# A change to a kernel

A Trainium2 kernel in Tile. Each change is traced through the code before it is run; then its result is given, and at the end why.

## The inputs

From the reference program:

~~~python
D_MODEL = 1024
BATCH = 1
SEQ = 256
DEPTH = 2
N_MIXERS = 2
N_A_LAYERS = (DEPTH + 1) // 2
N_B_LAYERS = DEPTH // 2
HGRN_EXPAND = 128
HGRN_HEADS = D_MODEL // HGRN_EXPAND
HGRN_FDIM = HGRN_HEADS * HGRN_EXPAND
HGRN_IDIM = D_MODEL // HGRN_HEADS
HGRN_CHUNK = 64
ATTN_HEADS = 8
ATTN_HEAD_DIM = D_MODEL // ATTN_HEADS
MOBA_BLOCK = 256
MOBA_TOPK = 3
MOBA_QCHUNK = 32
REL_BUCKETS = 32
REL_MAX_DISTANCE = 1024
D_FF = -(-(8 * D_MODEL) // (3 * 256)) * 256
RMS_EPS = 1e-6
kernel_name = "hgrn2_moba_interleaved_hybrid"
_drawn_inputs = setup_inputs
def setup_inputs(seed: int = 0) -> dict:
    key = jax.random.key(seed)
    ks = jax.random.split(key, 14)
    nrm = lambda k, shape, fan_in: jax.random.normal(k, shape, jnp.float32) * (fan_in ** -0.5)
    gain = lambda k, shape: 1.0 + 0.02 * jax.random.normal(k, shape, jnp.float32)
    return {
        "x": jax.random.normal(ks[0], (BATCH, SEQ, D_MODEL), jnp.float32),
        "norm_mix": gain(ks[1], (DEPTH, D_MODEL)),
        "norm_ffn": gain(ks[2], (DEPTH, D_MODEL)),
        "hgrn_w_in": nrm(ks[3], (N_A_LAYERS, D_MODEL, 2 * HGRN_FDIM + 2 * D_MODEL), D_MODEL),
        "hgrn_lb_logits": 1.0 + 0.1 * jax.random.normal(ks[4], (N_A_LAYERS + 1, HGRN_FDIM), jnp.float32),
        "hgrn_out_norm": gain(ks[5], (N_A_LAYERS, D_MODEL)),
        "hgrn_w_out": nrm(ks[6], (N_A_LAYERS, D_MODEL, D_MODEL), D_MODEL),
        "moba_w_in": nrm(ks[7], (N_B_LAYERS, D_MODEL, 3 * D_MODEL), D_MODEL),
        "moba_w_out": nrm(ks[8], (N_B_LAYERS, D_MODEL, D_MODEL), D_MODEL),
        "rel_bias_table": 0.5 * jax.random.normal(ks[9], (REL_BUCKETS, ATTN_HEADS), jnp.float32),
        "ffn_w13": nrm(ks[10], (DEPTH, D_MODEL, 2 * D_FF), D_MODEL),
        "ffn_w2": nrm(ks[11], (DEPTH, D_FF, D_MODEL), D_FF),
        "final_norm": gain(ks[12], (D_MODEL,)),
    }
def setup_inputs(seed=0):
    import zlib
    import numpy as np
    out = dict(_drawn_inputs(seed))
    spreads = {}
    factors = {'norm_mix': 3.82,
     'norm_ffn': 2.915,
     'hgrn_lb_logits': 6.041,
     'hgrn_out_norm': 4.554,
     'final_norm': 2.883}
    for name, (base, spread) in spreads.items():
        noise = np.random.default_rng([zlib.crc32(name.encode()), seed]).standard_normal(out[name].shape)
        drawn = base * np.exp(spread * noise) if base else spread * noise
        out[name] = __import__('jax').numpy.asarray(drawn.astype(out[name].dtype))
    for name, factor in factors.items():
        out[name] = (out[name] * factor).astype(out[name].dtype)
    return out
~~~

## The kernel

This version passes the check below. Parts that the changes do not touch are left out, as marked.

~~~python
from contextlib import ExitStack
import concourse.bass as bass
import concourse.tile as tile
from concourse import mybir
from concourse._compat import with_exitstack
from concourse.masks import make_identity
FT = mybir.dt.float32
FR = mybir.dt.float32r
I32 = mybir.dt.int32
U8 = mybir.dt.uint8
AF = mybir.ActivationFunctionType
OP = mybir.AluOpType
P = 128
S = 256
D = 1024
DFF = 2816
NH = 8
KT = D // P
FTN = DFF // P
EPS = 1e-6
SCALE = float(P) ** -0.5
MASKED = -1.0e30
MAGIC = 0x5F3759DF
CHUNK = 1024
SUB = 1024
FIRST = (512, 512, 512, 512)
LEVELS = (2, 4, 8, 16)
JOINT = {4: 20, 8: 24, 16: 32, 32: 48, 64: 0}
EVEN = slice(56, 56 + P)
NOH = 640
BUCKET_STARTS = tuple(range(17)) + (21, 27, 35, 46, 59, 77, 99, 128, 166, 216)
def quad(layer, k):
    return [("ffn_w2", layer, k + a, 512 * b, 512) for a, b in ((0, 1), (1, 0), (1, 1), (0, 0))]
def weight_plan():
    plan = []
    def token_major(name, c0):
        for k in range(KT - 2):
            for nh in range(2):
                plan.append((name, 0, k, c0 + 512 * nh, 512))
        for nh in range(2):
            for k in (KT - 2, KT - 1):
                plan.append((name, 0, k, c0 + 512 * nh, 512))
    def column(name, layer, c0, ks=range(KT)):
        for k in ks:
            plan.append((name, layer, k, c0, P))
    def rows(name, layer, k):
        for j in range(KT):
            plan.append((name, layer, k, P * j, P))
    def last_rows(name, layer, nk):
        for j in range(KT):
            column(name, layer, P * j, (nk - 2, nk - 1))
    def all_rows(name):
        for k in range(KT - 2):
            rows(name, 0, k)
        last_rows(name, 0, KT)
# ... lines 56 to 85 left out
NCOLS = sum(p[4] for p in weight_plan())
NCHUNK = NCOLS // CHUNK
assert NCHUNK * CHUNK == NCOLS
class Buf:
    def __init__(self, ring):
        self.ring, self.tile, self.readers, self.writers, self.held = ring, None, [], [], False
    def __getitem__(self, i):
        return self.tile[i]
class Ring:
    def __init__(self, make, bufs):
        self.make, self.bufs, self.past = make, bufs, []
    def new(self, held=False):
        b = Buf(self)
        b.held = held
        return b
class Slots:
    def __init__(self, tiles):
        self.slots = [[t, None, True] for t in tiles]
    def new(self, held=False):
        b = Buf(self)
        b.held = held
        return b
    def first(self, order):
        best = None
        for s in self.slots:
            t = None if not s[2] else 0.0 if s[1] is None else order.done(s[1])
            if t is not None and (best is None or t < best[0]):
                best = t, s
        return best
    def take(self, b, order):
        s = self.first(order)[1]
        b.tile, s[1] = s[0], b
class Op:
    __slots__ = ("eng", "cost", "fn", "deps", "alloc", "due", "seq", "end", "nbytes", "early", "after")
class Order:
    LAT = 130.0
    WINDOW = 450.0
    EARLY = 1500.0
    def __init__(self):
        self.clock = {"V": 0.0, "A": 0.0, "G": 0.0, "S": 0.0}
        self.now = 0.0
        self.tile = 0.0
        self.dma = 0.0
        self.wait = {"V": [], "A": [], "G": [], "S": [], "T": []}
        self.seq = 0
    def op(self, eng, cost, fn, reads=(), writes=(), alloc=(), due=0.0, nbytes=0, early=None):
        o = Op()
        o.early = self.EARLY if early is None else early
        o.after = None
        o.eng, o.cost, o.fn, o.alloc, o.nbytes = eng, cost, fn, tuple(alloc), nbytes
        o.due, o.end, o.seq = self.tile + due, None, self.seq
        self.seq += 1
        deps = []
        for b in reads:
            deps += b.writers
        for b in writes:
            deps += b.readers
        o.deps = [d for d in dict.fromkeys(deps)]
        for b in reads:
            b.readers.append(o)
        for b in tuple(writes) + o.alloc:
            b.writers.append(o)
        self.wait[eng].append(o)
        return o
    def free_at(self, ring):
        if isinstance(ring, Slots):
            got = ring.first(self)
            return None if got is None else got[0]
        if len(ring.past) < ring.bufs:
            return 0.0
        return self.done(ring.past[-ring.bufs])
    def done(self, b):
        if b.held:
            return None
        t = 0.0
        for u in b.readers + b.writers:
            if u.end is None:
                return None
            t = max(t, u.end)
        return t
# ... lines 166 to 179 left out
    def emit(self, o, t):
# ... lines 181 to 191 left out
        for b in o.alloc:
            if isinstance(b.ring, Slots):
                b.ring.take(b, self)
                continue
            b.tile = b.ring.make()
            b.ring.past.append(b)
        o.fn()
    def pick(self, eng, limit):
        best = None
        for o in self.wait[eng]:
            if best is not None and (o.due, o.seq) > (best[0].due, best[0].seq):
                continue
            t = self.ready(o)
            if t is not None and t <= limit - (o.early if eng == "T" else 0.0):
                best = (o, t)
        return best
# ... lines 208 to 235 left out
        raise RuntimeError([(o.eng, o.due, o.fn) for w in self.wait.values() for o in w][:20])
    def written(self, *bufs):
        def cond():
            t = 0.0
            for b in bufs:
                if not b.writers:
                    return None
                for w in b.writers:
                    if w.end is None:
                        return None
                    t = max(t, w.end)
            return t + self.LAT
        self.need(cond)
    def main(self, cost, tiles=0.0):
        self.now += cost
        self.tile += tiles
    def flush(self):
        while any(self.wait.values()):
            self.pump()
            self.now += 25.0
def cv(n, fast=False):
    return ((n / 2 if fast else n) + 66) / 0.96
def ca(n, ptr=0):
    return n / 1.2 + 93 + 93 * ptr
def cg(n):
    return 150 + 2.1 * n
def ct(n):
    return 4 * max(n, P) / 2.4 + 3
MM = 109.2
@with_exitstack
def hybrid_trunk(ctx: ExitStack, tc: tile.TileContext, wts, xT, par, gfin, tab, onehot, masks, out):
    nc = tc.nc
    V, A, G, T = nc.vector, nc.scalar, nc.gpsimd, nc.tensor
    ctx.enter_context(tc.manual_schedule())
    sb = ctx.enter_context(tc.tile_pool(name="sb", bufs=1))
    ps = ctx.enter_context(tc.tile_pool(name="ps", bufs=4, space=bass.MemoryType.PSUM))
    dr = ctx.enter_context(tc.tile_pool(name="dr", bufs=1, space=bass.MemoryType.DRAM))
    od = Order()
    rings = {}
    def cut(b, off, *dims):
        t = b.tile if hasattr(b, "ring") else b
        return bass.AP(tensor=t.tensor, offset=t.offset + off, ap=[list(t.ap[0])] + [list(d) for d in dims])
    def ring(tag, shape, bufs, dt=FT):
        if tag not in rings:
            rings[tag] = Ring(lambda: sb.tile(shape, dt, name=tag, tag=tag, bufs=bufs), bufs)
        return rings[tag]
    def new(tag, shape, bufs=1, dt=FT, held=False):
        return ring(tag, shape, bufs, dt).new(held)
    def alias(tag, other, shape, dt=FT):
        o = rings[other]
        rings[tag] = Ring(lambda: sb.tile(shape, dt, name=tag, tag=other, bufs=o.bufs), o.bufs)
        rings[tag].past = o.past
    def lay_out():
        sb.tile([P, 96], FT, name="lead")
        for t in ("whi", "wlo"):
            ring(t, [P, SUB], NSUB, FR).make()
        sb.tile([P, 48], FT, name="gap")
        for k in range(KT):
            for part in "hl":
                ring(f"x{part}{k}", [P, S], 2, FR).make()
        for m in (1, 2, 4, 8, 16, 32, 64):
            for part in "qk":
                ring(f"{part}{m}", [P, S], 2).make()
    def fixed(tag, shape, dt=FT):
        b = new(tag, shape, 1, dt)
        b.tile = b.ring.make()
        return b
    for g in "AB":
        rings["ps" + g] = Ring(lambda g=g: ps.tile([P, 512], FT, name="ps" + g, tag=g, bufs=4), 4)
    def bank(g, held=False):
        return rings["ps" + g].new(held)
    def main_bank(g):
        b = bank(g, held=True)
        r = b.ring
        od.need(lambda: od.free_at(r))
        b.tile = r.make()
        r.past.append(b)
        return b
    class Mark:
        def __init__(self, end):
            self.end = end
    def wrote(b):
        b.writers = [Mark(od.now)]
    plan = weight_plan()
    RAW, NSUB = 6, 6
    lay_out()
    rings["raw"] = Slots([sb.tile([P, SUB], FT, name=f"raw{i}") for i in range(RAW)])
    wsum = sb.tile([P, SUB], FT, name="wsum")
# ... lines 324 to 335 left out
    def add_sub(kind, si, o, n, tiles):
        nonlocal at
        subs.append((kind, si, o, n, at))
        at += tiles
    for si, (_, n) in enumerate(segs):
# ... lines 341 to 344 left out
        elif si - 1 not in quads:
            for o in range(0, n, grain(si)):
                m = min(grain(si), n - o)
                add_sub("", si, o, m, m // P)
        if then:
# ... lines 350 to 357 left out
    def make_subs(upto):
        while ws["made"] < min(upto, len(subs)):
            i = ws["made"]
            kind, si, o, n, pos = subs[i]
# ... lines 362 to 387 left out
    def load(si, due):
        c0, m = segs[si]
        r = raws[si] = new("raw", [P, SUB], RAW)
        loads[si] = od.op("S", 60, lambda: nc.sync.dma_start(
            r[:, :m], wts[c0 // CHUNK, :, c0 % CHUNK:c0 % CHUNK + m]), alloc=[r], nbytes=m * 512, due=due)
    diffs, sums, splits = {}, {}, []
    def quad_sums(si, due):
# ... lines 395 to 403 left out
        halves = lambda t: t.rearrange("p (z c) -> p z c", z=2)
        od.op("V", cv(SUB), lambda: V.tensor_tensor(halves(t.tile), halves(a.tile), cut(b, 512, (-512, 2), (1, 512)),
                                                    op=OP.add), reads=[a, b], alloc=[t],
              due=due - 8 if quads[si] == FTN - 6 else due + 1)
# ... lines 408 to 415 left out
        def __init__(self, i, c, n):
            self.i, self.c, self.n = i, c, n
        @property
        def hi(self):
            od.written(hi_b[self.i])
            return hi_b[self.i][:, self.c:self.c + self.n]
        @property
        def lo(self):
            od.written(lo_b[self.i])
            return lo_b[self.i][:, self.c:self.c + self.n]
    keep = {"from": None}
    def piece(name, layer, k, c0, n):
        assert plan[ws["piece"]] == (name, layer, k, c0, n), (plan[ws["piece"]], (name, layer, k, c0, n))
        ws["piece"] += 1
        return sub_piece("", n)
    def sub_piece(kind, n):
        if ws["col"] == subs[ws["sub"]][3]:
            ws["sub"] += 1
            ws["col"] = 0
            if keep["from"] is None:
                free_subs(ws["sub"])
        i, c = ws["sub"], ws["col"]
        assert subs[i][0] == kind
        make_subs(i + NSUB + 4)
        ws["col"] += n
        return Piece(i, c, n)
    def free_subs(upto):
        for j in range(max(0, upto - 12), upto):
            if hi_b[j].held:
                hi_b[j].held = lo_b[j].held = False
                hi_b[j].readers.append(Mark(od.now))
                lo_b[j].readers.append(Mark(od.now))
    def mm(o, a, b, start=False, stop=False):
        T.matmul(o, a, b, start=start, stop=stop, skip_group_check=True)
    class X:
        def __init__(self, tag, k, bufs=2):
            self.h = new(f"{tag}h{k}", [P, S], bufs, FR, held=True)
            self.l = new(f"{tag}l{k}", [P, S], bufs, FR, held=True)
        @property
        def hi(self):
            od.written(self.h)
            return self.h.tile
        @property
        def lo(self):
            od.written(self.l)
            return self.l.tile
        def free(self):
            for b in (self.h, self.l):
                b.held = False
                b.readers.append(Mark(od.now))
    def mm_w(o, w, x, start=False, stop=False):
        mm(o, w.hi, x.hi, start=start)
        od.main(MM)
        mm(o, w.lo, x.hi)
        od.main(MM)
        mm(o, w.hi, x.lo, stop=stop)
        od.main(MM, 1)
        od.pump()
    def mm_x(o, x, w, tt, start=False, stop=False, cost=2 * MM, tiles=2.0):
        c = slice(tt * P, tt * P + P)
        mm(o, x.hi[:, c], w.hi, start=start)
        od.main(cost, tiles / 3)
        mm(o, x.hi[:, c], w.lo)
        od.main(cost, tiles / 3)
        od.pump()
        mm(o, x.lo[:, c], w.hi, stop=stop)
        od.main(cost, tiles / 3)
        od.pump()
    warm = sb.tile([P, 1], FT, name="warm")
    V.memset(warm, 0.0)
    A.activation(warm, warm, AF.Copy)
    ones128 = sb.tile([P, P], FT, name="ones128")
    V.memset(ones128, 1.0)
    ones = ones128[:, 0:1]
    mhalf = sb.tile([P, 2], FT, name="mhalf")
    V.memset(mhalf, -0.5)
    ident = sb.tile([P, P], FT, name="ident")
    make_identity(nc, ident)
    wb = main_bank("A")
    for _ in range(8):
        mm(wb[:, :P], ident, ident, start=True, stop=True)
    wb.held = False
    od.clock["A"] = 2900.0
# ... lines 499 to 501 left out
        def __init__(self, si):
            self.si = si
        @property
        def end(self):
            o = loads.get(self.si)
            return None if o is None or o.end is None else 0.0
    od.op("S", 60, lambda: A.dma_start(pv.tile, par), writes=[pv], nbytes=32768, due=-100)
    ahead = sb.tile([P, 4, 1], FT, name="ahead")
    od.op("S", 60, lambda: A.dma_start(ahead, wts[1:5, :, 0:1].rearrange("c p x -> p c x")), nbytes=2048, due=-99)
    hT = sb.tile([P, KT, S], FT, name="hT")
# ... lines 512 to 518 left out
    NMK = 2 * P + 64 * 2 * len(LEVELS)
    bt = new("bt", [P, NH * 3 * P])
    bt.tile = bt.ring.make()
    def inside(tag, c0, n, bufs, b=bt):
        turn = [0]
        def make():
            turn[0] += 1
            c = c0 + n * ((turn[0] - 1) % bufs)
            return b.tile[:, c:c + n]
        rings[tag] = Ring(make, bufs)
        return c0 + n * bufs
# ... lines 530 to 535 left out
    o = od.op("S", 60, lambda: nc.sync.dma_start(mk.tile, masks), writes=[mk], nbytes=NMK * P, due=65)
# ... lines 537 to 540 left out
    for z in (od.op("S", 60, lambda: nc.sync.dma_start(oh.tile, onehot), writes=[oh], nbytes=60000, due=100),
              od.op("S", 60, lambda: nc.sync.dma_start(tb[:32, :], tab), writes=[tb], nbytes=4000, due=100)):
        z.deps.append(Issued(13))
    gain = lambda i: pv[:, i, :]
    def split_x(x, k, g, due):
        hi, lo, h = x[k].h, x[k].l, hb[k]
        od.op("A", ca(S, 1), lambda: A.activation(hi.tile, hT[:, k, :], AF.Copy, scale=gain(g)[:, k:k + 1]),
              reads=[h, pv], alloc=[hi], due=due)
        od.op("V", 396, lambda: V.scalar_tensor_tensor(lo.tile, hT[:, k, :], gain(g)[:, k:k + 1], hi.tile.bitcast(FT),
                                                       op0=OP.mult, op1=OP.subtract),
              reads=[h, pv, hi], alloc=[lo], due=due + .1)
    class Stats:
        def __init__(self):
            self.acc = None
        def add(self, fn, n, bs, due):
            if self.acc is None:
                self.acc = a = new("sqacc", [P, 512], 2)
                od.op("A", ca(n), lambda: A.activation(a[:, :n], fn(), AF.Square), reads=bs, alloc=[a], due=due)
            else:
                a = self.acc
                s = new("sq", [P, 512], 2)
                od.op("A", ca(n), lambda: A.activation(s[:, :n], fn(), AF.Square), reads=bs, alloc=[s], due=due)
                od.op("V", cv(n), lambda: V.tensor_tensor(a[:, :n], a[:, :n], s[:, :n], op=OP.add),
                      reads=[s, a], writes=[a], due=due)
        def add_half(self, i, fn, bs, due):
            c = slice(i % 2 * S, i % 2 * S + S)
            if i % 2 == 0:
                self.part = new(*(("sqacc", [P, 512], 2) if self.acc is None else ("sq", [P, 512], 2)))
# ... lines 569 to 577 left out
        def finish(self, g, due, pow_cost=500):
# ... lines 579 to 582 left out
            def sums():
                for tt in range(2):
                    mm(b[:, tt:tt + 1], a[:, tt * P:tt * P + P], ones, start=(tt == 0), stop=True)
            od.op("T", 430, sums, reads=[a], alloc=[b], due=due, early=700.0)
            v = new("nv", [P, 2], 2)
# ... lines 588 to 592 left out
            def spread():
                for tt in range(2):
                    T.transpose(c[:, tt * P:tt * P + P], y[:, tt:tt + 1].to_broadcast([P, P]), ident)
# ... lines 596 to 626 left out
    def token_major(name, c0, x, g, evac, late, order=(("hi", "hi"), ("lo", "hi"), ("hi", "lo"))):
        banks = [[main_bank(g) for _ in range(2)] for _ in range(2)]
        for k in range(KT - 2):
            for nh in range(2):
                w = piece(name, 0, k, c0 + 512 * nh, 512)
                if k < late:
                    for of, part in order:
                        for tt in range(2):
                            mm(banks[nh][tt][:, :], getattr(x[k], of)[:, tt * P:tt * P + P], getattr(w, part),
                               start=(k == 0 and (of, part) == ("hi", "hi")))
                            od.main(2 * MM, 2 / 3)
                            od.pump()
                    continue
                for tt in range(2):
                    mm_x(banks[nh][tt][:, :], x[k], w, tt, start=(k == 0))
# ... lines 642 to 653 left out
    def feature_major(name, layer, c0, x, g):
        b = main_bank(g)
        for k in range(KT):
            mm_w(b[:, :S], piece(name, layer, k, c0, P), x[k], start=(k == 0), stop=(k == KT - 1))
        wrote(b)
        b.held = False
        return b
# ... lines 661 to 681 left out
    def scaled_x(k):
        f = new("xsf", [P, S], 3)
        hi, lo = xs[k].h, xs[k].l
        due = 72 + 1.5 * k
        od.op("V", 396, lambda: V.scalar_tensor_tensor(f.tile, hT[:, k, :], gain(0)[:, k:k + 1], st0.row.tile,
                                                       op0=OP.mult, op1=OP.mult), reads=[st0.row, hb[k]],
              alloc=[f], due=due)
        od.op("A", ca(S), lambda: A.activation(hi.tile, f.tile, AF.Copy), reads=[f], alloc=[hi], due=due)
        od.op("V", cv(S), lambda: V.tensor_tensor(lo.tile, f.tile, hi.tile.bitcast(FT), op=OP.subtract),
              reads=[f, hi], alloc=[lo], due=due)
# ... lines 692 to 696 left out
    def evac_i(nh, tt, b):
        od.op("A", ca(512, 1), lambda: A.activation(ii[:, tt, 512 * nh:512 * nh + 512], b[:, :], AF.Copy,
                                                    scale=st0.col[:, tt:tt + 1]),
              reads=[b, st0.col], writes=[ii], due=4)
# ... lines 701 to 708 left out
    def normed(h, b, due):
        if h:
            return b, lambda: b[:, :S]
        t = new("xsf", [P, S], 3)
        od.op("V", cv(S), lambda: V.tensor_tensor(t.tile, b[:, :S], st0.row.tile, op=OP.mult), reads=[b, st0.row],
              alloc=[t], due=due)
        return t, lambda: t.tile
    class Core:
        def __init__(self, h):
            self.h = h
            self.f = new("ff", [P, S], 2)
            self.so = new("so", [P, S], 3)
            self.Q = {m: new(f"q{m}", [P, S], 2) for m in (4, 8, 16, 32, 64)}
            self.even = new("q2", [P, S], 2)
            self.k1 = new("k1", [P, S], 2)
            self.K = {m: new(f"k{m}", [P, S], 2) for m in (2, 4, 8, 16, 32)}
            self.K[64], self.kk = new("k128", [P, P], 2), new("k64", [P, S], 2)
            self.tot = {1: self.f}
        def forget(self, b):
# ... lines 728 to 734 left out
            od.op("A", ca(P), lambda: A.activation(k1[:, :P].rearrange("p (a t) -> p a t", a=2), first(f, 1), AF.Identity,
                                                   scale=-1.0, bias=1.0), reads=[f], alloc=[k1], due=7)
            od.op("A", ca(P), lambda: A.activation(second(k2, 1), second(f, 1), AF.Identity, scale=-1.0, bias=1.0),
                  reads=[f], alloc=[k2], due=7)
            for m in (1, 2, 4, 8, 16, 32):
                a, t = self.tot[m], new(f"tot{2 * m}", [P, S // (2 * m)], 2)
                self.tot[2 * m] = t
                def prod(a=a, t=t):
                    v = a.tile.rearrange("p (b z) -> p b z", z=2)
                    G.tensor_tensor(t.tile, v[:, :, 0], v[:, :, 1], op=OP.mult)
                od.op("G", cg(S // (2 * m)), prod, reads=[a], alloc=[t], due=8)
        def query(self, b):
# ... lines 747 to 756 left out
            od.op("G", cg(P), lambda: G.tensor_tensor(
                ev[:, EVEN].rearrange("p (a t) -> p a t", a=2), cut(mov, P, (192, 2), (1, 64)),
                k1[:, :P].rearrange("p (a t) -> p a t", a=2), op=OP.mult), reads=[mov, k1], alloc=[ev], due=8)
            for n, m in enumerate((1, 2, 4, 8, 16, 32, 64)):
                self.step(m, 9 + 3 * n)
            self.scores(30)
        def gate(self, b):
            so = self.so
            b, src = normed(self.h, b, 12)
            od.op("A", ca(S), lambda: A.activation(so.tile, src(), AF.Sigmoid), reads=[b], alloc=[so], due=12)
        def step(self, m, due):
            Q, K, tot = self.Q, self.K, self.tot[m]
            if m < 64:
                k, kn = self.k1 if m == 1 else K[2], K[2]
                n = P // m
                bc = lambda z: cut(tot, z, (n + 1 - 2 * z, 2), (2, n // 2), (0, m))
                if m == 1:
                    q, pair = self.mov, self.tot[2]
                    od.op("V", cv(P), lambda: V.tensor_tensor(
                        cut(q, 0, (385, 2), (64, 2), (2, 32)), cut(q, P, (192, 2), (1, 2), (2, 32)),
                        cut(tot, 0, (P + 1, 2), (2, 2), (4, 32)), op=OP.mult), reads=[q, tot], writes=[q], due=due)
                    od.op("V", cv(P), lambda: V.tensor_tensor(
                        cut(q, 1, (383, 2), (64, 2), (2, 32)), cut(q, 192, (64, 2), (1, 2), (2, 32)),
                        cut(pair, 0, (64, 2), (1, 2), (2, 32)), op=OP.mult), reads=[q, pair], writes=[q], due=due)
                    od.op("V", cv(P), lambda: V.tensor_tensor(
                        first(kn, 1), k[:, :P].rearrange("p (a t) -> p a t", a=2), second(tot, 1), op=OP.mult),
                        reads=[k, tot], writes=[kn], due=due)
                    return
                elif m == 2:
                    q, qn = self.mov, Q[4]
                    of = lambda z: cut(q, 64 * z, (448 - P * z, 2), (2, 32), (1, 2))
                else:
                    q, qn = Q[m], Q[2 * m]
                    of = lambda z: (first, second)[z](q, m)
                od.op("V", cv(P), lambda: V.tensor_tensor(second(qn, m), of(1), bc(0), op=OP.mult), reads=[q, tot],
                      alloc=[qn], due=due)
                o = od.op("A", ca(P), lambda: A.activation(first(qn, m), of(0), AF.Copy), reads=[q], writes=[qn],
                          due=due + .1)
                o.deps.append(qn.writers[0])
                kk, kn = self.kk, K[2 * m]
                if m == 2:
                    od.op("V", cv(P), lambda: V.tensor_tensor(first(kk, m), first(k, m), bc(1), op=OP.mult),
                          reads=[k, tot], alloc=[kk], due=due)
                    o = od.op("A", ca(P), lambda: A.activation(second(kk, m), second(k, m), AF.Copy), reads=[k],
                              writes=[kk], due=due + .1)
                    o.deps.append(kk.writers[0])
                else:
                    od.op("V", cv(P), lambda: V.tensor_tensor(first(kk, m), first(kk, m), bc(1), op=OP.mult),
                          reads=[kk, tot], writes=[kk], due=due)
                od.op("A", ca(P), lambda: A.activation(
                    joint(kn, 2 * m).rearrange("p (b z i) -> p b z i", z=2, i=2 * m),
                    cut(kk, 0, (4 * m, 32 // m), (P + 2 * m, 2), (1, 2 * m)), AF.Copy), reads=[kk], alloc=[kn], due=due + .2)
                return
            self.q128 = q = new("q128", [P, P], 2)
            Q, k = Q[64], self.kk
            def last():
                A.activation(q[:, :64], Q[:, P:192], AF.Copy, scale=tot[:, 3:4])
                A.activation(q[:, 64:], Q[:, 192:], AF.Copy)
                A.activation(k[:, :64], k[:, :64], AF.Copy, scale=tot[:, 1:2])
            od.op("A", 3 * ca(64) + 186, last, reads=[Q, k, tot], writes=[k], alloc=[q], due=due)
        def scores(self, due):
            h, Q, K, mov = self.h, self.Q, self.K, self.mov
            pm = pms[h % 2]
            moff = {m: 2 * P + P * i for i, m in enumerate(LEVELS)}
            def take(m, src):
                d = ((2 * m, 64 // m), (1, m))
                V.copy_predicated(cut(pm, m, (S - m, 2), *d), cut(mk, moff[m], (64, 2), (m, 64 // m), (1, m)), src)
            def level(b, c, m):
                mm(b[:, c:c + P], joint(K[m], m), second(Q[m], m), start=True, stop=True)
            b0 = bank("A")
            ev = self.even
            def s0():
                for a, (c, to) in enumerate(((64, 64), (S, 192))):
                    mm(b0[:, to:to + P].rearrange("p (y x) -> p y x", y=2), K[2][:, a * P:a * P + P],
                       cut(mov, c, (P, 2), (1, 64)), start=True, stop=True)
            od.op("T", 2 * ct(P), s0, reads=[K[2], mov], alloc=[b0], due=due)
            def s0e():
                v = b0[:, :384].rearrange("p (a y x) -> p a y x", a=2, y=3)[:, :, 0:3:2]
                V.copy_predicated(pm[:, 0:3:2].rearrange("p a (x z) -> p a z x", z=2),
                                  mk[:, :2 * P].rearrange("p (a z x) -> p a z x", a=2, z=2), v)
            od.op("V", cv(P), lambda: take(2, cut(b0, 64, (192, 2), (2, 32), (1, 2))), reads=[b0, mk], writes=[pm], due=due)
            b, o1 = bank("A"), None
            for i, m in enumerate((4, 8, 16)):
                o = od.op("T", ct(P), lambda m=m, i=i: level(b, P * i, m), reads=[K[m], Q[m]], due=due,
                          **(dict(writes=[b]) if i else dict(alloc=[b])))
                o.deps += [o1] if i else []
                o1 = o
                od.op("V", cv(P), lambda m=m, i=i: take(m, cut(b, P * i, (64, 2), (m, 64 // m), (1, m))), reads=[b, mk],
                      writes=[pm], due=due)
            od.op("T", ct(P), lambda: mm(cut(b0, 0, (320, 2), (1, 64)), ones128, ev[:, EVEN].rearrange("p (a x) -> p a x", a=2),
                                         start=True, stop=True), reads=[ev], writes=[b0], due=due)
            od.op("V", cv(S), s0e, reads=[b0, mk], writes=[pm], due=due)
            b3, o1 = bank("A"), None
            for i, m in enumerate((32, 64)):
                o = od.op("T", ct(P), lambda m=m, i=i: level(b3, P * i, m), reads=[K[m], Q[m]], due=due,
                          **(dict(writes=[b3]) if i else dict(alloc=[b3])))
                o.deps += [o1] if i else []
                o1 = o
            o3 = od.op("T", ct(P), lambda: mm(b3[:, 2 * P:3 * P], self.kk[:, :P], self.q128.tile, start=True, stop=True),
                       reads=[self.kk, self.q128], writes=[b3], due=due)
            o3.deps.append(o1)
            def far():
                for r, n, a, t, c in ((0, 32, 0, 32, 0), (64, 32, 0, 96, 32), (32, 32, 2, 0, 64), (96, 32, 2, 64, 96),
                                      (0, 64, 0, 64, P), (64, 64, 2, 0, 192)):
                    A.activation(pm[r:r + n, a, t:t + n], b3[r:r + n, c:c + n], AF.Copy)
                A.activation(pm[:, 1, :], b3[:, 2 * P:3 * P], AF.Copy)
            od.op("A", 1500, far, reads=[b3], writes=[pm], due=due)
            b4 = bank("A")
            hs = slice(h * P, h * P + P)
            def values():
                mm(b4[:, :S], ii[:, 0, hs], pm[:, 0:2, :].rearrange("p a t -> p (a t)"), start=True)
                mm(b4[:, P:S], ii[:, 1, hs], pm[:, 2, :], stop=True)
            od.op("T", ct(S) + ct(P), values, reads=[ii, pm], alloc=[b4], due=due)
            self.b4 = b4
        def result(self):
            h, so, b4 = self.h, self.so, self.b4
            due = 30
            us[h] = X("x", h)
            hi, lo = us[h].h, us[h].l
            u = new("u", [P, S], 3)
            od.op("V", 396, lambda: V.scalar_tensor_tensor(u.tile, b4[:, :S], gain(4)[:, h:h + 1], so.tile, op0=OP.mult,
                                                           op1=OP.mult), reads=[b4, so], alloc=[u], due=due)
            sto.add_half(h, lambda: b4[:, :S], [b4], due)
            od.op("A", ca(S), lambda: A.activation(hi.tile, u.tile, AF.Copy), reads=[u], alloc=[hi], due=due)
            od.op("V", cv(S), lambda: V.tensor_tensor(lo.tile, u.tile, hi.tile.bitcast(FT), op=OP.subtract),
                  reads=[u, hi], alloc=[lo], due=due)
    for i, (tag, n, pad) in enumerate((("sgf", S, 16), ("ff", S, 48), ("mov", 512, 56))):
        sb.tile([P, pad], FT, name=f"gap{i}")
        ring(tag, [P, n], 2).make()
    first = lambda b, m: cut(b, 0, (P + m, 2), (2 * m, 64 // m), *[(1, m)][:m - 1])
    joint = lambda b, m: b[:, JOINT[m]:JOINT[m] + P]
    second = lambda b, m: cut(b, m, (P - m, 2), (2 * m, 64 // m), *[(1, m)][:m - 1])
    for h in range(NH):
        c = Core(h)
# ... lines 891 to 905 left out
    alias("lg", "mov", [P, 512])
    alias("pt", "sq", [P, 512])
    x1 = {k: X("x", k) for k in range(KT)}
    st1 = Stats()
# ... lines 910 to 913 left out
    REP = 16
    scr = dr.tile([P, NOH], FT, name="scr")
# ... lines 916 to 925 left out
    for eb, c0, n in zip(ebs, (0, 384), (384, NOH - 384)):
        def biases(eb=eb, c0=c0, n=n):
            mm(eb[:, :n], tbh.tile, ohr[:, c0:c0 + n], start=True)
            mm(eb[:, :n], tbl.tile, ohr[:, c0:c0 + n], stop=True)
        od.op("T", 500, biases, reads=[tbh, tbl, ohr], alloc=[eb], due=40)
        al = dict(writes=[e]) if c0 else dict(alloc=[e])
# ... lines 932 to 947 left out
    def first_four(layer, bk, x, hidden):
        for k in range(KT - 2):
            w = {}
            keep["from"] = ws["sub"]
            for j in range(4):
                for half in range(2):
                    w[j, half] = piece("ffn_w13", layer, k, half * DFF + P * j, P)
                    o = bk[j][:, half * S:half * S + S]
                    mm(o, w[j, half].hi, x[k].hi, start=(k == 0 and half == 0))
                    od.main(MM)
                    mm(o, w[j, half].lo, x[k].hi)
                    od.main(MM, .67)
                    od.pump()
            for j in range(4):
                for half in range(2):
                    mm(bk[j][:, half * S:half * S + S], w[j, half].hi, x[k].lo)
                    od.main(MM, .33)
                od.pump()
# ... lines 966 to 975 left out
    def gate_up(layer, j, b, x):
        for half in range(2):
            for k in range(KT):
                mm_w(b[:, half * S:half * S + S], piece("ffn_w13", layer, k, half * DFF + P * j, P), x[k],
                     start=(k == 0 and half == 0), stop=(k == KT - 1))
        wrote(b)
# ... lines 982 to 985 left out
    QUADS = (FTN - 4) // 2
    class Strassen:
        def __init__(self, layer, x, stats, main, places, quadrants, turns, also=None):
            self.turns = turns
            self.layer, self.x, self.stats, self.places, self.quadrants = layer, x, stats, places, quadrants
            self.hs, self.ops, self.pair, self.m, self.read, self.folds = {}, {}, {}, {}, {}, {}
            self.filled = set() if layer == 0 else set(quadrants)
            self.minus = new("fm", [P, 2], 1)
# ... lines 994 to 1021 left out
        def wait_fold(self, nh, tt):
            for i in (2, 3):
                if self.final[nh, tt] is self.m[i]:
                    od.need(lambda: self.read[i][0].end)
        def hidden(self, j, b, copied):
# ... lines 1027 to 1035 left out
            if j < 2 * QUADS:
                if j % 2 == 0:
                    self.pair[j // 2] = new("uu", [P, 512], 2)
                u = self.pair[j // 2]
                c = slice(j % 2 * S, j % 2 * S + S)
                od.op("V", cv(S), lambda: V.tensor_tensor(u[:, c], b[:, S:], s.tile, op=OP.mult), reads=[b, s], due=due,
                      **(dict(writes=[u]) if j % 2 else dict(alloc=[u])))
# ... lines 1043 to 1046 left out
            od.op("V", cv(S), lambda: V.tensor_tensor(u.tile, b[:, S:], s.tile, op=OP.mult), reads=[b, s], alloc=[u],
                  due=due)
            self.hs[j] = X("h", (2 * QUADS + j) % 7)
            self.split(self.hs[j], u, lambda: u.tile, S, due + 4)
        def split(self, x, b, src, n, due):
            hi, lo = x.h, x.l
            r = (lambda t: t) if n != "z" else lambda t: t.rearrange("p (z t) -> p z t", z=2)
            n = S if n == "z" else n
            od.op("A", ca(n), lambda: A.activation(r(hi[:, :n]), src(), AF.Copy), reads=[b], alloc=[hi], due=due)
            od.op("V", cv(n), lambda: V.tensor_tensor(r(lo[:, :n]), src(), r(hi[:, :n].bitcast(FT)), op=OP.subtract),
                  reads=[b, hi], alloc=[lo], due=due)
        def combine(self, p, u):
# ... lines 1059 to 1066 left out
            self.split(x["a"], a, lambda: a.tile, S, due)
            self.split(x["c"], u, lambda: cut(u, 0, (384, 2), (1, P)), "z", due + 1)
            od.op("V", cv(S), lambda: V.tensor_tensor(
                b.tile.rearrange("p (z t) -> p z t", z=2), u[:, P:384].rearrange("p (z t) -> p z t", z=2),
                cut(u, 0, (384, 2), (1, P)), op=OP.subtract), reads=[u], alloc=[b], due=due + 1)
            self.split(x["b"], b, lambda: b.tile, S, due + 1)
        def product(self, p, i, x, tt, w):
# ... lines 1074 to 1086 left out
            if p == QUADS - 1:
                wrote(m[i])
        def fold(self, i, *to):
            m, col = self.m[i], self.stats.col
            for tt, nh, plus in to:
                due = 0 if i == 3 else self.turns[tt, nh]
                c = col if plus else self.minus
# ... lines 1094 to 1096 left out
                def add(c=c, at=at, tt=tt, first=first):
                    if first:
                        V.tensor_scalar(at(), m[:, :], c[:, tt:tt + 1], None, op0=OP.mult)
                    else:
                        V.scalar_tensor_tensor(at(), m[:, :], c[:, tt:tt + 1], at(), op0=OP.mult, op1=OP.add)
# ... lines 1102 to 1107 left out
        def early(self, p):
            x = self.ops[p]
            self.product(p, 1, x["d"], 0, sub_piece("D", 512))
            w = sub_piece("", SUB)
            ws["piece"] += 4
            self.product(p, 2, x["a"], 1, Piece(w.i, 0, 512))
            self.product(p, 5, x["a"], 0, Piece(w.i, 512, 512))
            for t in "da":
                x[t].free()
            if p == QUADS - 1:
                self.behind = splits[w.i + 8]
# ... lines 1119 to 1136 left out
    od.written(sto.row)
    vv = new("ii", [P, 2, D])
    od.need(lambda: od.free_at(vv.ring))
    vv.tile = vv.ring.make()
    vv.ring.past.append(vv)
    extra = [vv.tile[:, 1, :], None, True]
    rings["raw"].slots.append(extra)
    part0 = [Buf(None) for _ in range(2)]
    quadrants = {(0, nh): (part0[nh], lambda nh=nh: vv[:, 0, 512 * nh:512 * nh + 512]) for nh in range(2)}
    for nh in range(2):
        yq = new("yq", [P, 512], 2)
# ... lines 1148 to 1152 left out
    def turned(i, nh):
        b = bank("B")
        def turn():
            for j in range(2):
                for tt in range(2):
                    c = 256 * (i % 2) + P * j
                    T.transpose(b[:, S * j + P * tt:S * j + P * tt + P], quadrants[tt, nh][1]()[:, c:c + P], ident)
        od.op("T", 450, turn, reads=[quadrants[tt, nh][0] for tt in range(2)], alloc=[b], due=0, early=700.0)
        residual(i, b, x2, 1, st2, None, 2)
    for nh, tt in ((0, 1), (0, 0), (1, 0), (1, 1)):
        b = f.final[nh, tt]
        f.wait_fold(nh, tt)
        for k in f.ks:
            mm_x(b[:, :], f.hs[k], w[k, nh], tt, stop=(k == FTN - 1))
        wrote(b)
        b.held = False
        q, at = quadrants[tt, nh]
        od.op("V", cv(512), lambda b=b, at=at, tt=tt: V.scalar_tensor_tensor(
            at(), b[:, :], st1.col[:, tt:tt + 1], at(), op0=OP.mult, op1=OP.add), reads=[b, q, st1.col], writes=[q],
            due=0).deps.extend(f.folds[tt, nh])
        if (nh, tt) in ((0, 0), (1, 1)):
            turned(2 * nh, nh)
            turned(2 * nh + 1, nh)
    for k in f.ks:
        f.hs[k].free()
    keep["from"] = None
    free_subs(ws["sub"])
    for i in (1, 4, 5):
        f.m[i].held = False
    od.need(lambda: 0.0 if extra[1] is None else od.done(extra[1]))
    st2.finish("B", 40, 1400)
    vsplit = {}
    def evac_v(nh, tt, b):
        if tt == 0:
            for h in range(4 * nh, 4 * nh + 4):
                w = vsplit[h] = rings[f"hh{h}" if h < 7 else "hl0"].new()
                c = slice((h - 4 * nh) * P, (h - 4 * nh) * P + P)
                od.op("A", ca(P, 1), lambda w=w, c=c: A.activation(w[:, :P], b[:, c], AF.Copy, scale=st2.col[:, 0:1]),
                      reads=[b, st2.col], alloc=[w], due=4)
                o = od.op("V", cv(P) + 60, lambda w=w, c=c: V.scalar_tensor_tensor(
                    w[:, P:], b[:, c], st2.col[:, 0:1], w[:, :P].bitcast(FT), op0=OP.mult, op1=OP.subtract),
                    reads=[b, st2.col, w], writes=[w], due=4)
            return
        od.op("A", ca(512, 1), lambda: A.activation(vv[:, tt, 512 * nh:512 * nh + 512], b[:, :], AF.Copy,
                                                    scale=st2.col[:, tt:tt + 1]), reads=[b, st2.col], writes=[vv], due=4)
    token_major("moba_w_in", 2 * D, x2, "A", evac_v, 1, (("hi", "hi"), ("hi", "lo"), ("lo", "hi")))
    ao = {}
    def attend(h, qb, kb):
        hs = slice(h * P, h * P + P)
        q, k = new("sgf", [P, S], 2), new("ff", [P, S], 2)
        kh, kl, qs, ph, pl = (rings[f"hl{i}"].new() for i in range(1, 6))
        od.op("V", 396, lambda: V.scalar_tensor_tensor(q.tile, qb[:, :S], SCALE, st2.row.tile, op0=OP.mult, op1=OP.mult),
              reads=[qb, st2.row], alloc=[q], due=2)
        od.op("V", cv(S), lambda: V.tensor_tensor(k.tile, kb[:, :S], st2.row.tile, op=OP.mult), reads=[kb, st2.row],
              alloc=[k], due=4)
        od.op("A", ca(S), lambda: A.activation(kh.tile, k.tile, AF.Copy), reads=[k], alloc=[kh], due=5)
        od.op("A", ca(P), lambda: A.activation(qs[:, :P], q[:, P:], AF.Copy), reads=[q], alloc=[qs], due=5)
        od.op("V", cv(P), lambda: V.tensor_tensor(qs[:, P:], q[:, P:], qs[:, :P].bitcast(FT), op=OP.subtract),
              reads=[q, qs], writes=[qs], due=5)
        od.op("V", cv(S), lambda: V.tensor_tensor(kl.tile, k.tile, kh.tile.bitcast(FT), op=OP.subtract),
              reads=[k, kh], alloc=[kl], due=5)
        lgb, ptb = rings["lg"].new(), rings["pt"].new()
        lg = lambda c: lgb.tile[:, c]
        pt = lambda c: ptb.tile[:, c]
        mx, sm = new("mx", [P, 2], 2), new("sm", [P, 2], 2)
        parts = ((0, slice(0, P), slice(h * 384, h * 384 + P)), (1, slice(P, 384), slice(h * 384 + P, h * 384 + 384)))
        b = bank("B")
        def scores():
            mm(b[:, P:384], qs[:, :P], kh.tile, start=True)
            mm(b[:, P:384], qs[:, P:], kh.tile)
            mm(b[:, P:384], qs[:, :P], kl.tile)
            mm(b[:, :P], q[:, :P], k[:, :P], stop=True)
        od.op("T", ct(P) + 3 * MM, scores, reads=[q, k, qs, kh, kl], alloc=[b], due=8)
        def logits():
            for tt, c, hc in parts:
                V.tensor_tensor_reduce(lg(c), b[:, c], bt[:, hc], 1.0, -3.0e38, OP.add, OP.max, mx[:, tt:tt + 1])
            V.tensor_scalar(mx.tile, mx.tile, -1.0, None, op0=OP.mult)
        od.op("V", cv(P) + cv(S) + 200, logits, reads=[b, bt], alloc=[lgb, mx], due=10)
        def exps():
            for tt, c, _ in parts:
                A.activation(lg(c), lg(c), AF.Exp, bias=mx[:, tt:tt + 1], accum_out=sm[:, tt:tt + 1])
        od.op("A", 1000, exps, reads=[lgb, mx], writes=[lgb], alloc=[sm], due=12)
        def norm():
            V.reciprocal(sm.tile, sm.tile)
            for tt, c, _ in parts:
                V.tensor_scalar(lg(c), lg(c), sm[:, tt:tt + 1], None, op0=OP.mult)
        od.op("V", 500, norm, reads=[lgb, sm], writes=[lgb], due=14)
        b2 = bank("B")
        def flip():
            for i in range(3):
                T.transpose(b2[:, i * P:i * P + P], lg(slice(i * P, i * P + P)), ident)
        od.op("T", 330, flip, reads=[lgb], alloc=[b2], due=16)
        od.op("A", ca(S), lambda: A.activation(ph.tile, b2[:, :S], AF.Copy), reads=[b2], alloc=[ph], due=18)
        od.op("A", ca(P), lambda: A.activation(pt(slice(0, P)), b2[:, S:384], AF.Copy), reads=[b2], alloc=[ptb], due=18)
        od.op("V", cv(S), lambda: V.tensor_tensor(pl.tile, b2[:, :S], ph.tile.bitcast(FT), op=OP.subtract),
              reads=[b2, ph], alloc=[pl], due=18)
        b3 = bank("B")
        def values():
            w = vsplit[h]
            mm(b3[:, :S], w[:, :P], ph.tile, start=True)
            mm(b3[:, :S], w[:, P:], ph.tile)
            mm(b3[:, :S], w[:, :P], pl.tile)
            mm(b3[:, P:S], vv[:, 1, hs], pt(slice(0, P)), stop=True)
        od.op("T", ct(P) + 3 * MM, values, reads=[vv, vsplit[h], ptb, ph, pl], alloc=[b3], due=20)
        ao[h] = X("x", h)
        hi, lo = ao[h].h, ao[h].l
        od.op("A", ca(S), lambda: A.activation(hi.tile, b3[:, :S], AF.Copy), reads=[b3], alloc=[hi], due=22)
        od.op("V", cv(S), lambda: V.tensor_tensor(lo.tile, b3[:, :S], hi.tile.bitcast(FT), op=OP.subtract),
              reads=[b3, hi], alloc=[lo], due=22)
    for h in range(NH):
        qb = feature_major("moba_w_in", 0, P * h, x2, "A")
        kb = feature_major("moba_w_in", 0, D + P * h, x2, "A")
        attend(h, qb, kb)
    for k in range(KT):
        x2[k].free()
    x3 = {k: X("x", k) for k in range(KT)}
    st3 = Stats()
    banks3 = [main_bank("A") for _ in range(4)]
    for k in range(KT):
        out_rows("moba_w_out", 0, k, ao, banks3, KT, lambda i: residual(i, banks3[i], x3, 3, st3, None, 4 * i))
    st3.finish("A", 14)
    for i in (1, 2):
        rings["raw"].slots.append([bt.tile[:, D * i:D * i + D], None, True])
    gf = Buf(None)
    gf.tile = bt.tile[:, :D]
    od.op("S", 60, lambda: A.dma_start(gf.tile, gfin.to_broadcast([P, D])), writes=[bt], nbytes=524288, due=60)
    ht = new("ii", [P, 2, D])
    def flip_h(tt, half):
        b = bank("A")
        def turn():
            for i in range(4):
                T.transpose(b[:, i * P:i * P + P], hT[:, 4 * half + i, tt * P:tt * P + P], ident)
        od.op("T", 450, turn, reads=hb, alloc=[b], due=34)
        al = dict(alloc=[ht]) if (tt, half) == (0, 0) else dict(writes=[ht])
        o = od.op("A", ca(512), lambda: A.activation(ht[:, tt, 512 * half:512 * half + 512], b[:, :], AF.Copy),
                  reads=[b], due=34 + tt + half, **al)
        if o.alloc == ():
            o.deps.append(ht.writers[0])
    for i in range(4):
        flip_h(i // 2, i % 2)
    final, folds = {}, {}
    FIN = ((1, 0, 256), (0, 0, 512), (1, 256, 256))
    class Final:
        def __init__(self, tt):
            self.tt = tt
            self.y = new("raw", [P, SUB], RAW)
            self.g = new("raw", [P, SUB], RAW)
            self.s = new("fs", [P, 3], 2)
        def part(self, i):
            nh, o, n = FIN[i]
            y, s, tt, b = self.y, self.s, self.tt, final[nh, self.tt]
            c = slice(512 * nh + o, 512 * nh + o + n)
            sq = new("sq", [P, 512], 2)
            due = 10 * tt + i
            def add():
                V.scalar_tensor_tensor(y[:, c], b[:, o:o + n], st3.col[:, tt:tt + 1], ht[:, tt, c], op0=OP.mult, op1=OP.add)
# ... lines 1309 to 1322 left out
        def end(self):
# ... lines 1324 to 1330 left out
            def better():
                V.scalar_tensor_tensor(w[:, 2:3], a.tile, a.tile, w[:, 1:2], op0=OP.mult, op1=OP.add)
                V.reciprocal(w[:, 2:3], w[:, 2:3])
                V.tensor_tensor(z.tile, a.tile, w[:, 2:3], op=OP.mult)
            od.op("V", 330, better, reads=[w, a], writes=[w], alloc=[z], due=due)
            for i, (lo, n) in enumerate(((0, 384), (384, 320), (704, 320)) if tt else ((0, D),)):
                c = slice(lo, lo + n)
                if i == 0:
                    od.op("A", ca(n, 1), lambda c=c: A.activation(y[:, c], self.g[:, c], AF.Copy, scale=z.tile),
# ... lines 1340 to 1354 left out
    for tt in range(2):
        fin = Final(tt)
        for i, (nh, o, n) in enumerate(FIN):
            b = final[nh, tt]
            f.wait_fold(nh, tt)
            for k in f.ks:
                p = w[k, nh]
                mm_x(b[:, o:o + n], f.hs[k], Piece(p.i, p.c + o, n), tt, stop=(k == FTN - 1), cost=n / 2.4 + 2.5)
            wrote(b)
            fin.part(i)
# ... lines 1365 to 1384 left out
def kernel(**inputs):
# ... lines 1386 to 1402 left out
    aps = [nc.dram_tensor(n, v.shape, mybir.dt.from_np(v.dtype), kind="ExternalInput").ap() for n, v in arrays.items()]
    aps.append(nc.dram_tensor("out_0_dram", (S, D), FT, kind="ExternalOutput").ap())
# ... lines 1405 to 1409 left out
~~~

## The check

Each version is built for the chip and then run in the instruction-level simulator with its race detector on. The run must end, and the outputs must be finite and agree with the reference within bounds. A version can fail by a data race, a semaphore race, a deadlock, NaN or inf, wrong values, a read of memory that it has not written, or a refusal by the build. The simulator fills memory that was never written with NaN and refuses most reads of bytes that still belong to an earlier tile. Tile gives a tile its slot at its first write; tiles of one tag take their slots in the order in which the code first writes them, while other ready work may be reordered; a deadlock over slots is found when the kernel is built.

## Change 1, to the kernel above

~~~diff
--- before.py
+++ after.py
@@ -822,7 +822,23 @@
                 d = ((2 * m, 64 // m), (1, m))
                 V.copy_predicated(cut(pm, m, (S - m, 2), *d), cut(mk, moff[m], (64, 2), (m, 64 // m), (1, m)), src)
             def level(b, c, m):
-                mm(b[:, c:c + P], joint(K[m], m), second(Q[m], m), start=True, stop=True)
+                k, n = joint(K[m], m), min(m, 16)
+                for g in range(2 if m == 64 else 4):
+                    if m == 64:
+                        p, keys, to, moving = slice(64 * g, 64 * g + 64), k[:, 64 * g:64 * g + 64], 64 * g, Q[m][:, 64 + 64 * g:P + 64 * g]
+                        T.matmul(b[p, c + to:c + to + 64], keys, moving, start=True, stop=True, skip_group_check=True,
+                                 tile_position=(0, 64 * g))
+                        continue
+                    p, keys = slice(32 * g, 32 * g + 32), k[:, 32 * g:32 * g + 32]
+                    if m == 32:
+                        z, j = g % 2, g // 2
+                        to, moving = 64 * z + 32 * j, Q[m][:, 32 + 96 * z + 64 * j:64 + 96 * z + 64 * j]
+                        o = b[p, c + to:c + to + 32]
+                    else:
+                        d = ((m, 16 // m), (1, m))
+                        o = cut(b[p, :], c + 16 * g, (64, 2), *d)
+                        moving = cut(Q[m], m + 32 * g, (P - m, 2), (2 * m, 16 // m), (1, m))
+                    T.matmul(o, keys, moving, start=True, stop=True, skip_group_check=True, tile_position=(0, 32 * g))
             b0 = bank("A")
             ev = self.even
             def s0():
~~~

### Trace

1. The diff has one hunk, the body of `level(b, c, m)`. One 128×128×128 fp32 matmul into `b[:, c:c + P]` becomes four matmuls (m = 4, 8, 16, 32) or two (m = 64). Each takes a column slice of `joint(K[m], m)` as stationary operand, a slice of `Q[m]` as moving operand, and a partition slice of the PSUM bank, with `tile_position=(0, 32 * g)` or `(0, 64 * g)`. The banks are tag A: `b` (c = 0, 128, 256 for m = 4, 8, 16) and `b3` (c = 0, 128 for m = 32, 64). The name `n` is unused. No pool, tag, semaphore or `od.op` declaration changes. Much of each 128×128 block is no longer written.

2. Old layout. Partition p is column p of `joint(K[m], m)`. `second(Q[m], m)` has offset m and dims (P − m, 2), (2m, 64/m), (1, m). Output column 64z + m·j + i therefore comes from Q column m + (128 − m)z + 2m·j + i, with j < 64/m.

3. m = 4, 8, 16: does each written column get the same Q column as before? The output is offset `c + 16 * g` with dims (64, 2), (m, 16/m), (1, m), so column 64z + 16g + m·j' + i and j = 16g/m + j'. The old Q column is m + (128 − m)z + 32g + 2m·j' + i, which is `cut(Q[m], m + 32 * g, (P - m, 2), (2 * m, 16 // m), (1, m))`.
- m = 4, g = 0: output 0–15 and 64–79; Q from 4 and from 128.
- m = 4, g = 3: output 48–63 and 112–127; last Q column 4 + 96 + 124 + 24 + 3 = 251.
- m = 16, g = 2, c = 256: output 288–303 and 352–367; Q 80–95 and 192–207.
- m = 16, g = 3: highest bank column 256 + 48 + 64 + 15 = 383, inside 512.
Both sides count 32 elements, and the Q columns are a subset of those the old matmul read. For m = 16 the middle dim has count 1, a step that is never taken.

4. `cut(b[p, :], ...)` is new: the argument is an access pattern, not a `Buf`. `t = b.tile if hasattr(b, "ring") else b` takes the pattern itself. `t.offset` carries the start partition and `t.ap[0]` is [row, 32], so partitions come from dim 0 alone, as the Trainium skill, "SBUF — State Buffer", requires. The later steps, 64 and m, stay inside the 512-column row.

5. Is the reduced region enough for the reader of `b`? `take(m, cut(b, P * i, (64, 2), (m, 64 // m), (1, m)))` reads all 128 partitions × all 128 columns of the block as the source of `copy_predicated`. The new code writes only 32 of those columns per quadrant, so three quarters of the source were not written by `level`. Two questions follow: which elements the mask selects, and whether the unselected ones may be read.

6. Selection. The K copy is `cut(kk, 0, (4 * m, 32 // m), (P + 2 * m, 2), (1, 2 * m))` into `joint(kn, 2 * m)`. With M = 2m, joint column 2M·b + M·z + i holds kk column 2M·b + (128 + M)z + i. For z = 0 this is the first half of block b of token tile 0. For z = 1 it is physical column 128 + 2M·b + M + i, in tile 1. Block b thus occupies partitions 2M·b to 2M·b + 2M − 1, and its queries sit in output columns 64z + M·b + i. For M = 4, quadrant g holds b = 4g..4g+3, whose columns are 16g..16g+15 (+64z). For M = 16, quadrant g holds b = g, columns 16g..16g+15. The matching key-query pairs all lie in the written region. The mask contents are built in code that is left out; the `far` copies in step 8 show this same block-diagonal pairing for m = 32 and 64.

7. Unselected elements. The source pattern of `copy_predicated` names them regardless of the mask. For m = 4 on partition 0, columns 16–63 and 80–127 of `b` are in the pattern. `b = bank("A")` is a fresh tile from `ps.tile([P, 512], FT, name="ps" + g, tag=g, bufs=4)`, made in `emit` when the m = 4 op allocates it. Its only printed writers are the three `level` calls, on disjoint column blocks 0–127, 128–255 and 256–383. `start=True` clears written-bits and leaves data alone, per the Trainium skill, "PSUM — Partial Sum Buffer". Those bytes were last written under an earlier tag-A tile: by head 0 the four A slots have served `wb` and later banks of that tag. The simulator refuses most reads of bytes still belonging to an earlier tile.
The passing code offers a comparison. `take(2, cut(b0, 64, (192, 2), (2, 32), (1, 2)))` reads columns 64–127 and 256–319, both written by `s0` (64–191, 192–319). `s0e` reads 0–63, 128–191, 192–255 and 320–383; the `ones128` matmul fills 0–63 and 320–383, and `s0` the rest. Every predicated source there is fully written under its own tile. After the change `take(4, ...)` of head 0 reads 128 × 96 elements that tile `b` never wrote: a read of foreign or unwritten PSUM, on every schedule.

8. `b3`, read by `far`. For m = 32, g = 0..3 gives (z, j) = (0,0), (1,0), (0,1), (1,1) and `to` = 0, 64, 32, 96 on partitions 0, 32, 64, 96. `far` reads (r, c) = (0,0), (64,32), (32,64), (96,96), each 32 × 32, an exact match. The Q slices are 32–63, 128–159, 96–127 and 192–223; the old formula 32 + 96z + 64j gives the same starts. For m = 64, g = 0 writes partitions 0–63, columns 128–191, from Q 64–127; g = 1 writes partitions 64–127, columns 192–255, from Q 128–191. `far` reads (0, P) and (64, 192), 64 × 64. Columns 256–383 remain fully written by `o3`. This bank is clean.

9. Legality and ordering. The column tile position equals the output's start partition (0/32/64/96, or 0/64), and the row position 0 equals the operands' start partition, as the Trainium skill, "TensorE: Matmul & The Clock Gate", demands. All pieces share row tile 0 and write different quadrants, so no row-tile bank collision arises. Every matmul has `start=True, stop=True`, so nothing accumulates. The reads `[K[m], Q[m]]` and the written bank are as declared, and Tile still orders TensorE writes against `take` on the same bank.

10. Weighing. The index arithmetic is right, `b3` is covered exactly, and the operands follow the tiling rules, so a refusal by the build is the lesser risk. The fault met first is the full-block source of `take` for m = 4 in head 0, three quarters of which tile `b` does not write. A pass would need the masked-off elements to escape the read check, which the printed lines do not provide. The forecast is a refused read of stale or unwritten PSUM.

Verdict before the run: it reads memory that it has not written, or goes out of bounds (chance of passing: 17 in 100).

### Result

The version read memory that it had not written, or went out of bounds.

~~~text
RuntimeError: Attempt to read data for psum tensor psA_732 (id: 16) accessed memory that's potentially conflicting with
  - psA_118 (line 304, id: 1)
~~~

## Trying a fix

Step 7 found this: `take` reads parts of its block that `level` left unwritten. `psA_732` is the tile being read; `psA_118`, made at line 304, is the earlier owner, likely `wb`. Bounding each predicated read to its quadrant's written columns keeps the smaller matmuls.

~~~diff
--- before.py
+++ after.py
@@ -822,4 +822,9 @@
                 d = ((2 * m, 64 // m), (1, m))
                 V.copy_predicated(cut(pm, m, (S - m, 2), *d), cut(mk, moff[m], (64, 2), (m, 64 // m), (1, m)), src)
+            def take_parts(m, b, c):
+                for g in range(4):
+                    p, d = slice(32 * g, 32 * g + 32), ((64, 2), (m, 16 // m), (1, m))
+                    V.copy_predicated(cut(pm[p, :, :], m + 32 * g, (S - m, 2), (2 * m, 16 // m), (1, m)),
+                                      cut(mk[p, :], moff[m] + 16 * g, *d), cut(b[p, :], c + 16 * g, *d))
             def level(b, c, m):
                 k, n = joint(K[m], m), min(m, 16)
@@ -858,5 +863,5 @@
                 o.deps += [o1] if i else []
                 o1 = o
-                od.op("V", cv(P), lambda m=m, i=i: take(m, cut(b, P * i, (64, 2), (m, 64 // m), (1, m))), reads=[b, mk],
+                od.op("V", 4 * cv(32), lambda m=m, i=i: take_parts(m, b, P * i), reads=[b, mk],
                       writes=[pm], due=due)
             od.op("T", ct(P), lambda: mm(cut(b0, 0, (320, 2), (1, 64)), ones128, ev[:, EVEN].rearrange("p (a x) -> p a x", a=2),
~~~

Each of the four copies now names exactly the 32 partitions and 32 columns that one matmul wrote; destination and mask move by 32g and 16g to match. `take(2, ...)` and `far` already read only written bytes. No tile or space is added. The remaining risks are a left-out mask that selects pairs outside these blocks, the partition slices of `pm` and `mk`, and a changed emission order from the larger V cost. A pass is likely. Chance of passing: 84 in 100.

The patched version passed the check.

The pass confirms that bounding the predicated reads to the columns written in each quadrant cures the fault with the smaller matmuls kept; the patched version was not run on a chip. Outputs within bounds bear out that `mk` selects nothing needed outside the diagonal blocks. That `wb` was the earlier owner stays a guess. Given up: one `copy_predicated` per level becomes four for m = 4, 8, 16.

## Why change 1 failed

The rule comes from the check: for most reads, the bytes that an access pattern reads must have been written under the current tile. The full-block `take` was safe before the change because `mm(b[:, c:c + P], joint(K[m], m), second(Q[m], m), start=True, stop=True)` filled all that it names.

On a chip, the Trainium skill, "PSUM — Partial Sum Buffer", says unwritten bytes keep old data and stay readable. Harm would need `mk` to select a stale element; the mask values are left out, so likely only the checker objects (not run).

The trace in hindsight. The forecast was right, and by the real cause. Step 7 decided it, and its comparison of source and written region holds.

Step 6 rested on mask contents built in left-out code, and said so; the patched version, which copies only the blocks that step derives, gave values within bounds. In step 7, the claim that all four A slots had served earlier banks by head 0 leans on left-out lines; the message confirms an earlier tag-A owner.

The patched version settles that the build accepts the tiled matmuls. As it altered only the `take` side of the m = 4, 8, 16 levels, it also bears out `take` as the reader: masked-off source elements do not escape the read check. The tiled matmuls into `b3` of step 8 ran unchanged in it, and the outputs agreed.

To carry over. When a matmul is narrowed to write only the useful sub-blocks of a fresh PSUM tile, list every later reader's full access pattern and compare it with the written region; the check counts the source of `copy_predicated` as read in full, whatever the mask selects.
